# A change to a kernel

A Trainium2 kernel in Tile for eight cores. Each change is traced through the code before it is run; then its result is given, and at the end why.

## The inputs

From the reference program:

~~~python
D_MODEL = 1024
BATCH = 1
SEQ = 512
DEPTH = 1
D_MIX = D_MODEL
D_NSA = D_MIX // 2
D_CONV = D_MIX - D_NSA
HEAD_DIM = 64
N_HEADS = D_NSA // HEAD_DIM
N_KV = 2
REP = N_HEADS // N_KV
KV_W = N_KV * HEAD_DIM
N_GATES = 3 * N_HEADS
D_IN = D_NSA + 6 * KV_W + N_GATES + 3 * D_CONV
L_CMP = 32
S_CMP = 16
L_SLC = 64
N_SEL = 16
WINDOW = 512
Q_BLOCK = 128
CMP_HIDDEN = 256
CONV_W = 3
D_FF = 2816
N_BUCKETS = 32
MAX_DIST = 128
RMS_EPS = 1e-6
NEG = -1e30
FORCE_BONUS = 1e4
kernel_name = "hybrid_nsa_shortconv_convffn_block"
_drawn_inputs = setup_float32
def setup_float32(seed: int = 0) -> dict:
    key = jax.random.key(0)
    ks = jax.random.split(key, 20)
    def nrm(k, shape, scale):
        return jax.random.normal(k, shape, jnp.float32) * scale
    return {
        'x': nrm(ks[0], (BATCH, SEQ, D_MODEL), 1.0),
        'norm_mix_pre': 1.0 + nrm(ks[1], (DEPTH, D_MODEL), 0.05),
        'norm_mix_post': 1.0 + nrm(ks[2], (DEPTH, D_MODEL), 0.05),
        'norm_ffn_pre': 1.0 + nrm(ks[3], (DEPTH, D_MODEL), 0.05),
        'norm_ffn_post': 1.0 + nrm(ks[4], (DEPTH, D_MODEL), 0.05),
        'w_in': nrm(ks[5], (DEPTH, D_MODEL, D_IN), D_MODEL ** -0.5),
        'pe_cmp_k': nrm(ks[6], (DEPTH, L_CMP, HEAD_DIM), 0.5),
        'pe_cmp_v': nrm(ks[7], (DEPTH, L_CMP, HEAD_DIM), 0.5),
        'w_cmp_k1': nrm(ks[8], (DEPTH, L_CMP * HEAD_DIM, CMP_HIDDEN), (L_CMP * HEAD_DIM) ** -0.5),
        'w_cmp_k2': nrm(ks[9], (DEPTH, CMP_HIDDEN, HEAD_DIM), CMP_HIDDEN ** -0.5),
        'w_cmp_v1': nrm(ks[10], (DEPTH, L_CMP * HEAD_DIM, CMP_HIDDEN), (L_CMP * HEAD_DIM) ** -0.5),
        'w_cmp_v2': nrm(ks[11], (DEPTH, CMP_HIDDEN, HEAD_DIM), CMP_HIDDEN ** -0.5),
        'rel_bias': nrm(ks[12], (N_HEADS, N_BUCKETS), 0.5),
        'conv_mix_w': nrm(ks[13], (DEPTH, CONV_W, D_CONV), CONV_W ** -0.5),
        'w_out': nrm(ks[14], (DEPTH, D_MIX, D_MODEL), D_MIX ** -0.5),
        'w_ffn_up': nrm(ks[15], (DEPTH, D_MODEL, 2 * D_FF), D_MODEL ** -0.5),
        'ffn_conv_w': nrm(ks[16], (DEPTH, CONV_W, 2 * D_FF), CONV_W ** -0.5),
        'w_ffn_down': nrm(ks[17], (DEPTH, D_FF, D_MODEL), D_FF ** -0.5),
    }
def setup_float32(seed=0):
    import zlib
    import numpy as np
    out = dict(_drawn_inputs(seed))
    spreads = {}
    factors = {'pe_cmp_k': 3.597}
    for name, (base, spread) in spreads.items():
        noise = np.random.default_rng([zlib.crc32(name.encode()), seed]).standard_normal(out[name].shape)
        drawn = base * np.exp(spread * noise) if base else spread * noise
        out[name] = jnp.asarray(drawn.astype(out[name].dtype))
    for name, factor in factors.items():
        out[name] = (out[name] * factor).astype(out[name].dtype)
    return out
def setup_inputs():
    return {k: jnp.asarray(v).astype(jnp.bfloat16) for k, v in setup_float32(0).items()}
~~~

## The kernel

This version passes the check below. Parts that the changes do not touch are left out, as marked.

~~~python
import math
import ml_dtypes
import numpy as np
from concourse import bass, mybir
from concourse.libnrt import PhysicalAddress
from concourse.replica_groups import logical_to_physical_core_id
BF = mybir.dt.bfloat16
F32 = mybir.dt.float32
ACT = mybir.ActivationFunctionType
ALU = mybir.AluOpType
AX = mybir.AxisListType.X
GROUPS = [list(range(8))]
NEG = -1e30
EPS = 1e-6
NE = 992
NL = 383
D_FF = 2816
QUART = D_FF // 4
NT = 6
def input_shard_spec():
    every = ("core_a", "core_b", "hbm")
    return {
        "rel_bias": (every, None),
        "w_cmp_k1": (None, ("core_b", "hbm"), None),
        "w_cmp_v1": (None, ("core_b", "hbm"), None),
        "pe_cmp_k": (None, ("core_b", "hbm"), None),
        "pe_cmp_v": (None, ("core_b", "hbm"), None),
        "w_ffn_down": (None, ("core_b", "hbm"), None),
        "conv_mix_w": (None, None, every),
    }
def bucket(dist):
    d = np.maximum(dist, 0)
    df = np.maximum(d, 1).astype(np.float64)
    large = 16 + (np.log(df / 16) / math.log(128 / 16) * 16 + 1e-9).astype(np.int64)
    return np.where(d < 16, d, np.minimum(large, 31))
def one_hot_rows():
    dist = np.concatenate([np.arange(NE) - 511, 255 - np.arange(NL)])
    rows = np.zeros((33, NE + NL), np.float32)
    ok = dist >= 0
    rows[bucket(dist), np.arange(dist.size)] = 1.0
    rows[31, :] -= 1.0
    rows[:, ~ok] = 0.0
    rows[32, ~ok] = 1.0
    return rows
def bc(ap, dim, n):
    ap = ap.unsqueeze(dim)
    shape = list(ap.shape)
    shape[dim] = n
    return ap.broadcast_to(shape)
def kernel(tc, ins, outs):
    nc = tc.nc
    V, A, G, T, SP = nc.vector, nc.scalar, nc.gpsimd, nc.tensor, nc.sync
# ... lines 53 to 70 left out
    ):
        def bank(dtype=F32, cols=512, name="bk"):
            return ps.tile([128, cols], dtype, name=name, tag="b", bufs=4)
        def bank_e(dtype=F32, cols=512, name="be"):
            return ps.tile([128, cols], dtype, name=name, tag="e", bufs=4)
        def bank_d(dtype=F32, cols=512, name="bd"):
            return ps.tile([128, cols], dtype, name=name, tag="e", bufs=4)
        x_in = ins["x"]
        xt = [sb.tile([128, 1024], BF, name=f"xt{i}") for i in range(4)]
        cst = sb.tile([128, 385], BF, name="cst")
# ... lines 81 to 83 left out
        oh = sb.tile([33, NE + NL], BF, name="oh")
        gv = sb.tile([35, 128], BF, name="gv")
        tabc = sb.tile([33, 1], BF, name="tabc")
        pe_sb = sb.tile([8, 128], BF, name="pe_sb")
        mk = sb.tile([128, 16], BF, name="mk")
# ... lines 89 to 98 left out
        q4 = pid % 4
        w_in = ins["w_in"]
        wf = sb.tile([128, 8, 4, 128], BF, name="wf")
        wt = sb.tile([128, 8, 141], BF, name="wt")
        V.memset(wt[:, :, 64:65], 0.0)
        w1 = sb.tile([128, 8, 256], BF, name="w1")
        w2 = sb.tile([128, 2, 2, 64], BF, name="w2")
        def cols(c0, n):
            return w_in[0, :, bass.ds(c0, n)].rearrange("(k p) c -> p k c", p=128)
        kvo = grp * 64
        for gi, c0 in ((1, 768), (0, 512)):
# ... lines 110 to 113 left out
        for h, c0 in ((0, 896), (1, 1152)):
# ... lines 115 to 123 left out
        xo = sb.tile([68, 1024], BF, name="xo")
        gb = sb.tile([128, 256], BF, name="gb")
        wo = sb.tile([128, 8, 1024], BF, name="wo")
        wov = ins["w_out"][0].rearrange("(s r p) c -> s p r c", s=2, p=64)
        fcw = sb.tile([3, 2, QUART], BF, name="fcw")
        wup = sb.tile([128, 8, 2, QUART], BF, name="wup")
        wdn = sb.tile([128, NT, 1024], BF, name="wdn")
        wd = ins["w_ffn_down"][0]
        def behind(one, after):
            tc.add_manual_dep(
                one.ins,
                after.ins.name,
                mybir.DependencyInfo(mybir.DependencyClass.Sync, mybir.DependencyReason.DATA),
                reason="bulk loads give way to exchanges",
            )
        own = grp * 8 + q4
        def cmp_loads(after):
            first = SP.dma_start(w1[0:64], ins["w_cmp_k1"][0].rearrange("(l d) h -> d l h", d=64))
            behind(first, after)
            SP.dma_start(w1[64:128], ins["w_cmp_v1"][0].rearrange("(l d) h -> d l h", d=64))
        def more_loads(after):
            first = SP.dma_start(wf[:, :, 3, 0:64], cols(pid * 64 + 2328, 64))
            behind(first, after)
            SP.dma_start(wf[:, :, 3, 64:128], cols(pid * 64 + 1816, 64))
            SP.dma_start(w2[:, 0], ins["w_cmp_k2"][0].rearrange("(r p) d -> p r d", p=128))
            SP.dma_start(w2[:, 1], ins["w_cmp_v2"][0].rearrange("(r p) d -> p r d", p=128))
            SP.dma_start(xo[2:34, :], x_in[0, bass.ds(own * 32, 32), :])
            SP.dma_start(xo[0:2, :], x_in[0, bass.ds(((own + 15) % 16) * 32 + 30, 2), :])
            SP.dma_start(xo[34:68, :], x_in[0, bass.ds(own * 32 + 126, 34), :])
            for cq in range(4):
                SP.dma_start(gb[32 * cq : 32 * cq + 32, :], ins["norm_ffn_post"][0:1, 256 * cq : 256 * cq + 256].broadcast_to([32, 256]))
            bulk = []
            def bulk_dma(dst, src):
                one = SP.dma_start(dst, src)
                if len(bulk) >= 3:
                    behind(one, bulk[-3])
                    bulk.append(one)
            for r in range(0, 8, 2):
                for h in range(2):
                    bulk_dma(wo[64 * h : 64 * h + 64, r : r + 2], wov[h][:, r : r + 2])
            for s in range(2):
                SP.dma_start(fcw[:, s], ins["ffn_conv_w"][0, :, bass.ds(q4 * QUART + s * D_FF, QUART)])
            for a, b in ((0, 352), (352, 704)):
                for s in range(2):
                    for k in (0, 4):
                        bulk_dma(
                            wup[:, k : k + 4, s, a:b],
                            ins["w_ffn_up"][0, k * 128 : k * 128 + 512, bass.ds(q4 * QUART + (s * D_FF + a), b - a)].rearrange(
                                "(k p) c -> p k c", p=128
                            ),
                        )
        gT = sb.tile([128, 28], F32, name="gT")
        onesd = sb.tile([128, 128], BF, name="onesd")
        V.memset(onesd[:], 1.0 / 1024.0)
        wrm = sb.tile([128, 512], BF, name="wrm")
        V.memset(wrm[:], 0.0)
        def warm(n):
            p_w = bank_d(name="p_w")
            for _ in range(n):
                T.matmul(p_w[:], onesd[:], wrm[:], start=True, stop=True)
        epst = sb.tile([128, 1], F32, name="epst")
        V.memset(epst[:], EPS)
        epst8 = sb.tile([1, 8], F32, name="epst8")
        V.memset(epst8[:], EPS)
        tiny = sb.tile([1, 8], F32, name="tiny")
        def rsqrt(dst, ms, scale=1.0):
            A.activation(dst, ms, ACT.Ln, bias=epst[:], scale=scale)
            A.activation(dst, dst, ACT.Exp, scale=-0.5)
        QA = sb.tile([128, 3, 512], BF, name="QA")
        KA = sb.tile([128, 2, 512], BF, name="KA")
        KC = sb.tile([128, 31], BF, name="KC")
        VA = sb.tile([128, 4, 129], BF, name="VA")
        VC = sb.tile([31, 65], BF, name="VC")
        z = sb.tile([128, 516], BF, name="z")
        b_g = sb.tile([128, 514], BF, name="b_g")
# ... lines 199 to 208 left out
        xg = sb.tile([128, 8, 512], BF, name="xg")
        ss = sb.tile([128, 4], F32, name="ss")
        rs = sb.tile([128, 4], F32, name="rs")
        p_xs = {}
        def x_turn(i):
            for hf in range(2):
                p_x = (bank_e if hf else bank)(BF, 1024, "p_x")
                for k in range(4):
                    T.transpose(p_x[:, k * 128 : k * 128 + 128], xt[i][:, (hf * 4 + k) * 128 : (hf * 4 + k) * 128 + 128], ident)
                p_xs[i, hf] = p_x
        def x_square(i):
            junk = wk.tile([128, 1024], BF, name="junk")
            A.activation(junk[:], xt[i][:], ACT.Square, accum_out=ss[:, i : i + 1])
# ... lines 222 to 234 left out
        junk = wk.tile([128, 1024], BF, name="junk")
# ... lines 236 to 239 left out
        for i in range(4):
            x_turn(i)
            x_evac(i, 0)
            x_evac(i, 1)
        def to_quad(cc, pieces):
            for arm in tc.SwitchCoreId([mybir.EngineType.Pool], n=128):
                me = arm.logical % 8
                base = arm.logical - me % 4
                for moves, sem in pieces:
                    sends = []
                    w = 4 // len(moves)
                    for m in range(4):
                        pa = PhysicalAddress.from_phys(logical_to_physical_core_id(base + m), node_id=arm.node_id_4)
                        for j, (src, dst) in enumerate(moves):
                            sends.append(
                                bass.RemoteDMATransfer(
                                    dma_engine_mask=((1 << w) - 1) << (4 * m + w * j),
                                    srcs=[src],
                                    dsts=[bass.Dst(dst(me % 4), rid=pa.rid, pnc=pa.pnc, write_sem=sem.sem)],
                                )
                            )
                    cc.remote_dma_fused(sends)
        mine = bass.ds(q4 * 128, 128)
        ownA = sb.tile([128, 128], BF, name="ownA")
        ownK = sb.tile([128, 128], BF, name="ownK")
        ownV = sb.tile([128, 141], BF, name="ownV")
        allA = sb.tile([128, 4, 128], BF, name="allA")
        allK = sb.tile([128, 4, 128], BF, name="allK")
        allV = sb.tile([128, 4, 141], BF, name="allV")
        lr_sb = sb.tile([1, NE + NL], BF, name="lr_sb")
        for c0 in range(0, NE + NL, 512):
            n = min(512, NE + NL - c0)
            p_l = bank_d(name="p_l")
            T.matmul(p_l[0:1, 0:n], tabc[:], oh[:, c0 : c0 + n], start=True, stop=True)
            A.copy(lr_sb[:, c0 : c0 + n], p_l[0:1, 0:n])
        rsqrt(rs[:], ss[:], 1.0 / 1024.0)
        dg = sb.tile([128, 4, 128], BF, name="dg")
        V.tensor_tensor(dg[:], bc(ident, 1, 4), bc(rs[:], 2, 128), ALU.mult)
        G.memset(QA[64:128], 0.0)
        R = sb.tile([128, 512], BF, name="R")
        def project(gi):
            p = bank(name="p_g")
            for k in range(8):
                T.matmul(p[:], wf[:, k, gi, :], xg[:, k, :], start=(k == 0), stop=(k == 7))
            return p
        W = sb.tile([128, 256], BF, name="W")
        WcT = sb.tile([31, 512], BF, name="WcT")
        lap = lr_sb[:]
        pst = lap.ap[0][0]
        A.dma_start(W[:], bass.AP(lap.tensor, lap.offset + NE, [[pst, 1], [1, 128], [1, 256]]))
        A.dma_start(WcT[:], bass.AP(lap.tensor, lap.offset, [[pst, 1], [16, 31], [1, 512]]))
        for gi, kv in ((1, ownK), (0, ownA)):
            p = bank_e(name="p_kv")
            for k in range(8):
                T.matmul(p[:, 0:128], wf[:, k, gi, :], xg[:, k, mine], start=(k == 0), stop=(k == 7))
            one = V.tensor_copy(kv[:], p[:, 0:128])
        cmp_loads(one)
        p_R = bank_d(name="p_R")
        T.matmul(p_R[:], onesd[:], dg[:].rearrange("p i t -> p (i t)"), start=True, stop=True)
        A.activation(R[:], p_R[:], ACT.Copy, scale=1024.0)
        pq = project(2)
        p = bank_e(name="p_kv")
        for k in range(8):
            T.matmul(p[:, 0:141], xg[:, k, mine], wt[:, k, :], start=(k == 0), stop=(k == 7))
        more_loads(A.copy(ownV[:], p[:, 0:141]))
        V.scalar_tensor_tensor(QA[0:64, 0, :], pq[0:64, :], 0.125, R[0:64, :], ALU.mult, ALU.mult)
        with tc.collective(replica_groups=GROUPS, shared_outs=[allA[:], allK[:], allV[:]], sems=2, stream="kv") as cc:
            to_quad(
                cc,
                [
                    ([(ownK[:], lambda m: allK[:, m]), (ownA[:], lambda m: allA[:, m])], cc.sems[0]),
                    ([(ownV[:], lambda m: allV[:, m])], cc.sems[1]),
                ],
            )
            cc.wait_inc(cc.sems[0], 16, acquire=[allA[:], allK[:]])
            cc.wait_inc(cc.sems[1], 16, acquire=[allV[:]])
        p_pe = bank_d(BF, 1024, "p_pe")
        T.transpose(p_pe[:, 0:8], pe_sb[:], cst[0:8, 0:8])
        peT = sb.tile([128, 8], BF, name="peT")
        A.copy(peT[:], p_pe[:, 0:8])
        p_g2 = bank_d(BF, 1024, "p_g2")
        T.transpose(p_g2[:, 0:27], gv[0:27, :], cst[0:27, 0:27])
        A.copy(gT[:, 8:27], p_g2[:, 8:27])
        gTb = sb.tile([128, 8], BF, name="gTb")
        A.copy(gTb[:], p_g2[:, 16:24])
        g12 = sb.tile([128, 8], F32, name="g12")
        G.tensor_tensor(g12[:], gT[:, 8:16], gT[:, 16:24], ALU.mult)
        cwd = sb.tile([128, 3, 64], BF, name="cwd")
        for j in range(3):
            G.tensor_scalar(cwd[64:128, j, :], cst[64:128, 64:128], gT[64:128, 24 + j : 25 + j], None, ALU.mult)
        mx = sb.tile([128, 4, 3], BF, name="mx")
        def scores(a):
            p_a = {}
            for i in range(4):
                n = 128 * (i + 1)
                if i != 1:
                    p_s = bank(name="p_s")
                o_ap = p_s[:, 128 : 128 + n] if i == 1 else p_s[:, 0:n]
                p_a[i] = o_ap
                T.matmul(o_ap, QA[:, a, i * 128 : i * 128 + 128], KA[:, a, 0:n], start=True, stop=False)
                w0 = 0 if i else 128
                T.matmul(o_ap[:, n - 256 + w0 : n], flip, W[:, w0:256], start=False, stop=True)
            for i in range(4):
                V.reduce_max(mx[:, i, a : a + 1], p_a[i], AX)
        def keys(a):
            lo = slice(64 * a, 64 * a + 64)
            V.tensor_tensor(KA[0:64, a, :], allK[lo].rearrange("p m t -> p (m t)"), R[lo, :], ALU.mult)
        keys(0)
        scores(0)
        kvc = sb.tile([128, 520], BF, name="kvc")
        V.tensor_tensor(kvc[:, 0:512], allA[:].rearrange("p m t -> p (m t)"), R[:], ALU.mult)
        kvp = sb.tile([128, 8, 31], BF, name="kvp")
        V.tensor_tensor(
            kvp[:],
            kvc[:, bass.ds(q4 * 8, 496)].rearrange("p (n l) -> p l n", l=16)[:, 0:8, :],
            bc(peT[:], 2, 31),
            ALU.add,
        )
        keys(1)
        V.tensor_copy(QA[0:64, 1, :], QA[0:64, 0, :])
        G.tensor_copy(QA[0:64, 2, :], QA[0:64, 0, :])
        hq = sb.tile([128, 4, 4, 31], BF, name="hq")
        hs = sb.tile([128, 4, 31], BF, name="hs")
        for s in range(2):
            for hc in range(2):
                p_h = bank_d(name="p_h")
                for l in range(8):
                    T.matmul(
                        p_h[:, 0:31],
                        w1[64 * s : 64 * s + 64, l, hc * 128 : hc * 128 + 128],
                        kvp[64 * s : 64 * s + 64, l, :],
                        start=(l == 0),
                        stop=(l == 7),
                    )
                A.copy(hs[:, 2 * s + hc, :], p_h[:, 0:31])
        with tc.collective(replica_groups=GROUPS, shared_outs=[hq[:]], sems=1, stream="cmp") as cc:
            to_quad(cc, [([(hs[:], lambda m: hq[:, m])], cc.sems[0])])
            cc.wait_inc(cc.sems[0], 16, acquire=[hq[:]])
        V.tensor_tensor(b_g[64:128, 2:514], pq[64:128, :], R[64:128, :], ALU.mult)
        px = project(3)
        x_t = sb.tile([128, 512], BF, name="x_t")
        A.copy(x_t[64:128, :], px[0:64, :])
        c_g = sb.tile([128, 512], BF, name="c_g")
        A.copy(c_g[64:128, :], px[64:128, :])
        R2 = sb.tile([128, 512], BF, name="R2")
        G.tensor_tensor(R2[64:128], R[64:128], R[64:128], ALU.mult)
        G.tensor_tensor(c_g[64:128, :], c_g[64:128, :], R2[64:128, :], ALU.mult)
        G.tensor_tensor(z[64:128, 4:516], c_g[64:128, :], x_t[64:128, :], ALU.mult)
        xTo = sb.tile([128, 8, 68], BF, name="xTo")
        xg2 = sb.tile([128, 8, 68], BF, name="xg2")
        sqx = sb.tile([128, 8, 68], BF, name="sqx")
        msx = sb.tile([128, 68], F32, name="msx")
        twod = sb.tile([128, 128], BF, name="twod")
        G.memset(twod[:], 2.0 / 1024.0)
        mkf = sb.tile([128, 1], F32, name="mkf")
        def own_rows():
            p_xo = bank_e(BF, 1024, "p_xo")
            for k in range(8):
                T.transpose(p_xo[:, k * 68 : k * 68 + 68], xo[:, k * 128 : k * 128 + 128], cst[0:68, 0:68])
            V.tensor_copy(mkf[:], mk[:, 8:9])
            A.copy(xTo[:], p_xo[:, 0:544].rearrange("p (k t) -> p k t", k=8))
            A.activation(xTo[:, :, 0:2], xTo[:, :, 0:2], ACT.Copy, scale=mkf[:])
            G.tensor_tensor(xg2[:], xTo[:], bc(gTb[:], 2, 68), ALU.mult)
            G.tensor_tensor(sqx[:], xTo[:], xTo[:], ALU.mult)
        stg = sb.tile([128, 8, 2, 34], BF, name="stg")
        gl = sb.tile([128, 4, 3], F32, name="gl")
        sg = sb.tile([128, 4, 3], F32, name="sg")
        o_sw = [None] * 4
        pts = {}
        def values_in():
            V.tensor_tensor(VA[:], allV[:, :, 0:129], bc(rs[:], 2, 129), ALU.mult)
            V.memset(VA[:, :, 64:65], 1.0)
            V.tensor_tensor(gl[:], allV[:, :, bass.ds(q4 * 3 + 129, 3)], bc(rs[:], 2, 3), ALU.mult)
        def gates():
            V.tensor_scalar(gl[:], gl[:], -80.0, None, ALU.max)
            A.activation(sg[:], gl[:], ACT.Exp, scale=-1.0)
            V.tensor_scalar(sg[:], sg[:], 1.0, None, ALU.add)
            V.reciprocal(sg[:], sg[:])
            V.tensor_scalar(sg[:, 0, 0:1], sg[:, 0, 0:1], cst[:, 256:257], None, ALU.mult)
        def maxes(a):
            p_m = bank_e(BF, 1024, name="p_m")
            for i in range(4):
                T.transpose(p_m[64:65, i * 128 : i * 128 + 128], mx[:, i, a : a + 1], ident)
            A.mul(QA[64:65, a, :], p_m[64:65, 0:512], -1.0)
        def probs(a, *tiles):
            p_t = bank_e(name="p_t")
            pt = wk.tile([128, 512], BF, name="pt", bufs=4)
            c0 = 0
            for i in tiles:
                for jj in range(i + 1):
                    o_ap = p_t[:, c0 : c0 + 128]
                    near = jj >= i - 1
                    T.matmul(o_ap, KA[:, a, jj * 128 : jj * 128 + 128], QA[:, a, i * 128 : i * 128 + 128], start=True, stop=not near)
                    if near:
                        w0 = (jj - i + 1) * 128
                        T.matmul(o_ap, W[:, w0 : w0 + 128], flip, start=False, stop=True)
                    pts[i, a, jj] = pt[:, c0 : c0 + 128]
                    c0 += 128
            A.activation(pt[:, 0:c0], p_t[:, 0:c0], ACT.Exp)
        p_os = {}
        def values(a, *tiles):
            if a not in p_os:
                p_os[a] = bank(name="p_o")
            for i in tiles:
                for jj in range(i + 1):
                    T.matmul(p_os[a][:, i * 65 : i * 65 + 65], pts[i, a, jj], VA[:, jj, 64 * a : 64 * a + 65], start=(jj == 0), stop=(jj == i))
        ofs = {}
        def gated(a, p_o):
            pv = p_o[:, 0:260].rearrange("p (i d) -> p i d", i=4)
            rc = sb.tile([128, 4], F32, name=f"rc{a}")
            one, v0 = (0, 1) if a == 1 else (64, 0)
            V.reciprocal(rc[:], pv[:, :, one])
            V.tensor_tensor(rc[:], rc[:], sg[:, :, (a + 1) % 3], ALU.mult)
            ofs[a] = sb.tile([128, 4, 64], BF, name=f"of{a}")
            V.tensor_tensor(ofs[a][:], pv[:, :, v0 : v0 + 64], bc(rc[:], 2, 64), ALU.mult)
        p_ot = {}
        def mix(a, start, stop):
            for tt in range(2):
                if start:
                    p_ot[tt] = bank_d(name=f"p_ot{tt}")
                for g in range(2):
                    i = 2 * g + tt
                    o = g * 130
                    if i == 0:
                        if start:
                            T.matmul(p_ot[tt][0:64, 0:2], ofs[a][:, 0, :], wrm[:, 0:2], start=True, stop=False)
                    else:
                        T.matmul(p_ot[tt][0:64, o : o + 2], ofs[a][:, i - 1, :], ident[:, 126:128], start=start and g == 0, stop=False)
                    T.matmul(p_ot[tt][0:64, o + 2 : o + 130], ofs[a][:, i, :], ident, start=False, stop=stop and g == 1)
        he = sb.tile([128, 4, 31], BF, name="he")
        def cmp_hidden():
            p_hq = bank_e(name="p_hq")
            for m in range(4):
                T.matmul(p_hq[:, 0:124], ident, hq[:, m].rearrange("p a n -> p (a n)"), start=(m == 0), stop=(m == 3))
            th = sb.tile([128, 124], F32, name="th")
            A.activation(th[:], p_hq[:, 0:124], ACT.Square)
            V.tensor_scalar(th[:], th[:], 0.044715, 1.0, ALU.mult, ALU.add)
            V.tensor_tensor(th[:], p_hq[:, 0:124], th[:], ALU.mult)
            V.tensor_scalar(th[:], th[:], -48.0, None, ALU.max)
            return p_hq, th
        def cmp_exp(hidden):
            A.activation(hidden[1][:], hidden[1][:], ACT.Exp, scale=-2.0 * math.sqrt(2.0 / math.pi))
        def cmp_gelu(hidden):
            p_hq, th = hidden
            hf = he[:].rearrange("p a n -> p (a n)")
            V.tensor_scalar(th[:], th[:], 1.0, None, ALU.add)
            V.reciprocal(th[:], th[:])
            V.tensor_tensor(hf, th[:], p_hq[:, 0:124], ALU.mult)
        def cmp_kv():
            p_kc = bank_e(name="p_kc")
            for hc in range(2):
                T.matmul(p_kc[0:64, 0:31], w2[:, 0, hc, :], he[:, hc, :], start=(hc == 0), stop=(hc == 1))
            V.tensor_copy(KC[0:64, :], p_kc[0:64, 0:31])
            p_vc = bank_e(name="p_vc")
            for hc in range(2):
                T.matmul(p_vc[0:31, 0:64], he[:, 2 + hc, :], w2[:, 1, hc, :], start=(hc == 0), stop=(hc == 1))
            V.tensor_copy(VC[:, 0:64], p_vc[0:31, 0:64])
        def cmp_scores():
            p_s = bank(name="p_sc")
            for i in range(4):
                o_ap = p_s[:, i * 31 : i * 31 + 31]
                T.matmul(o_ap, QA[:, 2, i * 128 : i * 128 + 128], KC[:], start=True, stop=False)
                T.matmul(o_ap, WcT[:, i * 128 : i * 128 + 128], flip31, start=False, stop=True)
            V.reduce_max(mx[:, :, 2], p_s[:, 0:124].rearrange("p (i n) -> p i n", i=4), AX)
        pc = sb.tile([31, 512], BF, name="pc")
        def cmp_probs():
            p_t = bank_e(name="p_tc")
            T.matmul(p_t[0:31, :], KC[:], QA[:, 2, :], start=True, stop=False)
            T.matmul(p_t[0:31, :], flip31, WcT[:], start=False, stop=True)
            A.activation(pc[:], p_t[0:31, :], ACT.Exp)
        def cmp_values():
            p_oc = bank(name="p_oc")
            pv = p_oc[:, 0:260].rearrange("p (i d) -> p i d", i=4)
            for i in range(4):
                T.matmul(pv[:, i, :], pc[:, i * 128 : i * 128 + 128], VC[:], start=True, stop=True)
            return p_oc
        def windows(ap, g_step):
            st = ap.ap[-1][0]
            return bass.AP(ap.tensor, ap.offset, [list(ap.ap[0]), [g_step * st, 2], [32 * st, 4], [st, 34]])
        ev = sb.tile([128, 8, 68], BF, name="ev")
        def exchange(lo, stream):
            with tc.collective(replica_groups=GROUPS, shared_outs=[ev[lo : lo + 64]], sems=1, stream=stream) as cc:
                (recv,) = cc.sems
                inc = cc.remote_dma_broadcast_einops(
                    ev[lo : lo + 64], stg[lo : lo + 64].rearrange("p s t w -> p s (t w)"), remote_sem=recv, rearrange="R p S f -> S p R f"
                )
                cc.wait_inc(recv, inc, acquire=[ev[lo : lo + 64]])
        def conv():
            for tt in range(2):
                p_z = bank_e(name="p_z")
                for g in range(2):
                    t0 = 256 * g + 128 * tt
                    for j in range(3):
                        T.matmul(
                            p_z[64:128, g * 130 : g * 130 + 130],
                            cwd[64:128, j, :],
                            z[64:128, t0 + j : t0 + j + 130],
                            start=(j == 0),
                            stop=(j == 2),
                        )
                V.tensor_tensor(
                    stg[64:128, :, tt, :].rearrange("p (g m) w -> p g m w", g=2),
                    windows(p_z[64:128, :], 130),
                    windows(b_g[64:128, 128 * tt :], 256),
                    ALU.mult,
                )
            exchange(64, "cv")
        fw = sb.tile([128, 2, NT, 4], F32, name="fw")
        def conv_weights():
            p = bank(BF, 1024, "p_fw")
            for s in range(2):
                for c in range(5):
                    o = (s * NT + c) * 4
                    T.transpose(p[:, o : o + 3], fcw[:, s, c * 128 : c * 128 + 128], cst[0:3, 0:3])
                T.transpose(p[64 * s : 64 * s + 64, 20:23], fcw[:, s, 640:704], cst[0:3, 0:3])
            V.tensor_copy(fw[:, 0, 5, 0:3], p[:, 20:23])
            V.tensor_copy(fw[:, :, 0:5, 0:3], p[:, 0 : 8 * NT].rearrange("p (s c t) -> p s c t", s=2, t=4)[:, :, 0:5, 0:3])
        maxes(0)
        scores(1)
        values_in()
        gates()
        probs(0, 0, 1)
        probs(0, 2)
        hidden = cmp_hidden()
        cmp_exp(hidden)
        cmp_gelu(hidden)
        probs(0, 3)
        maxes(1)
        own_rows()
        cmp_kv()
        values(0, 0, 1)
        values(0, 2)
        probs(1, 0, 1)
        cmp_scores()
        probs(1, 2)
        values(0, 3)
        maxes(2)
        gated(0, p_os[0])
        probs(1, 3)
        conv()
        cmp_probs()
        values(1, 0, 1)
        values(1, 2)
        mix(0, True, False)
        values(1, 3)
        p_oc = cmp_values()
        gated(1, p_os[1])
        gated(2, p_oc)
        warm(1)
        mix(1, False, False)
        mix(2, False, True)
        V.tensor_copy(stg[0:64, :, 0, :].rearrange("p (g m) w -> p g m w", g=2), windows(p_ot[0][0:64, :], 130))
        A.copy(stg[0:64, :, 1, :].rearrange("p (g m) w -> p g m w", g=2), windows(p_ot[1][0:64, :], 130))
        exchange(0, "ao")
        p_c = bank_d(name="p_c")
        for f in range(8):
            T.matmul(p_c[:, 0:68], onesd[:], sqx[:, f, :], start=(f == 0), stop=(f == 7))
        A.copy(msx[:], p_c[:, 0:68])
        conv_weights()
        warm(4)
        def late_weights(after):
            for a in range(6):
                lo = 64 if a == 5 else 0
                one = SP.dma_start(wdn[lo:128, a], wd[a * 128 : a * 128 + 128 - lo, :])
                behind(one, after)
        yg = sb.tile([128, 8, 68], BF, name="yg")
        yg2 = sb.tile([128, 8, 68], BF, name="yg2")
        sq = sb.tile([128, 8, 68], BF, name="sq")
        sqg = sb.tile([128, 8, 68], BF, name="sqg")
        yx = sb.tile([128, 8, 68], BF, name="yx")
        for q in range(4):
            p = bank(name="p_y")
            pq = p[:, 0:136].rearrange("p (f t) -> p f t", f=2)
            fs2 = slice(2 * q, 2 * q + 2)
            for f in range(2):
                fo = (2 * q + f) * 128
                for r in range(8):
                    T.matmul(pq[:, f, :], wo[:, r, fo : fo + 128], ev[:, r, :], start=(r == 0), stop=(r == 7))
            one = A.activation(sq[:, fs2], pq, ACT.Square)
            if q == 0:
                late_weights(one)
            V.tensor_tensor(yg[:, fs2], pq, bc(gT[:, 8 + 2 * q : 10 + 2 * q], 2, 68), ALU.mult)
            V.tensor_tensor(yx[:, fs2], yg[:, fs2], xTo[:, fs2], ALU.mult)
            A.activation(sqg[:, fs2], yg[:, fs2], ACT.Square)
            V.tensor_tensor(yg2[:, fs2], pq, bc(g12[:, fs2], 2, 68), ALU.mult)
        p_ms = bank_d(name="p_ms")
        for f in range(8):
            T.matmul(p_ms[:, 0:68], onesd[:], sq[:, f, :], start=(f == 0), stop=(f == 7))
        p_ab = bank_d(name="p_ab")
        for f in range(8):
            T.matmul(p_ab[:, 0:68], onesd[:], sqg[:, f, :], start=(f == 0), stop=(f == 7))
        for f in range(8):
            T.matmul(p_ab[:, 68:136], twod[:], yx[:, f, :], start=(f == 0), stop=(f == 7))
        ry = sb.tile([128, 68], F32, name="ry")
        rsqrt(ry[:], p_ms[:, 0:68])
        warm(16)
        x2 = sb.tile([128, 8, 68], BF, name="x2")
        x2g = sb.tile([128, 8, 68], BF, name="x2g")
        xa = sb.tile([128, 2, 4, 4, 68], BF, name="xa")
        r2 = sb.tile([128, 68], F32, name="r2")
        V.tensor_tensor(r2[:], p_ab[:, 0:68], ry[:], ALU.mult)
        V.tensor_tensor(r2[:], r2[:], p_ab[:, 68:136], ALU.add)
        V.tensor_tensor(r2[:], r2[:], ry[:], ALU.mult)
        V.tensor_tensor(r2[:], r2[:], msx[:], ALU.add)
        V.tensor_scalar(r2[:], r2[:], 0.0, None, ALU.max)
        rsqrt(r2[:], r2[:])
        A.activation(tiny[:], r2[0:1, 0:8], ACT.Gelu_apprx_tanh)
        for h in range(2):
            hs_ = slice(4 * h, 4 * h + 4)
            V.tensor_tensor(x2g[:, hs_], yg2[:, hs_], bc(ry[:], 1, 4), ALU.mult)
            V.tensor_tensor(x2g[:, hs_], x2g[:, hs_], xg2[:, hs_], ALU.add)
            V.tensor_tensor(x2g[:, hs_], x2g[:, hs_], bc(r2[:], 1, 4), ALU.mult)
        with tc.collective(replica_groups=GROUPS, shared_outs=[xa[:]], sems=2, stream="quad") as cc:
            to_quad(cc, [([(x2g[:, 4 * h : 4 * h + 4], lambda m, h=h: xa[:, h, m])], cc.sems[h]) for h in range(2)])
            for h in range(2):
                cc.wait_inc(cc.sems[h], 16, acquire=[xa[:, h]])
        p_d = {}
        acts = []
        wmix = sb.tile([128, 8, 128], BF, name="wmix")
        G.tensor_copy(wmix[:].rearrange("p k (s c) -> p k s c", s=2), wup[:, :, :, 640:704])
        pairm = sb.tile([128, 128], F32, name="pairm")
        G.tensor_copy(pairm[:], cst[:, 128:256])
        def down(tt, c):
            lo = 64 if c == 5 else 0
            for h in range(2):
                if c == 0:
                    p_d[tt, h] = bank_e(name=f"p_d{tt}{h}")
                T.matmul(
                    p_d[tt, h][:],
                    acts[c][lo:128, tt * 128 : tt * 128 + 128],
                    wdn[lo:128, c, h * 512 : h * 512 + 512],
                    start=(c == 0),
                    stop=(c == NT - 1),
                )
        us, ts = {}, {}
        def up(c, s):
            p = bank(name="p_u")
            pu = p[:, 0:272].rearrange("p (m t) -> p m t", m=4)
            for k in range(8):
                lhs = wup[:, k, s, c * 128 : c * 128 + 128] if c < 5 else wmix[:, k, :]
                T.matmul(pu, lhs, xa[:, k // 4, :, k % 4, :], start=(k == 0), stop=(k == 7))
            u = p[:, 0:272].rearrange("p (m w) -> p m w", w=34)
            t = wk.tile([128, 8, 32], F32, name="t", bufs=4)
            A.activation(t[:], u[:, :, 2:34], ACT.Copy, scale=fw[:, s, c, 2:3])
            us[c, s], ts[c, s] = u, t
        def taps(c, s):
# ... lines 686 to 689 left out
            if s == 0 and c < 5:
                ge = wk.tile([128, 4, 2, 32], F32, name="ge", bufs=2)
# ... lines 692 to 694 left out
            ac = sb.tile([128, 256], BF, name=f"ac{c}")
# ... lines 696 to 698 left out
            else:
                ge = wk.tile([128, 4, 2, 32], F32, name="ge", bufs=2)
# ... lines 701 to 703 left out
        xw = sb.tile([128, 2, 256], BF, name="xw")
        def residual():
            p = bank_e(BF, 1024, "p_xr")
            for tt in range(2):
                for f in range(8):
                    lo = 32 * (f // 2)
                    o = tt * 256 + (f % 2) * 128
                    T.transpose(p[lo : lo + 32, o : o + 128], x2[:, f, tt * 34 + 2 : tt * 34 + 34], ident, tile_position=(0, lo))
            A.copy(xw[:], p[:, 0:512].rearrange("p (t c) -> p t c", t=2))
# ... lines 713 to 735 left out
        for tt in range(2):
            yd = sb.tile([128, 1024], BF, name=f"yd{tt}")
# ... lines 738 to 740 left out
            rcvs.append(sb.tile([128, 4, 256], BF, name=f"rcv{tt}"))
        A.preload_act_table_set("natural_log_exp_and_others")
        with tc.collective(replica_groups=GROUPS, shared_outs=[r[:] for r in rcvs], sems=2, stream="red") as cc:
# ... lines 744 to 766 left out
            for tt in range(2):
                cc.wait_inc(cc.sems[tt], 16, acquire=[rcvs[tt][:]])
        warm(4)
        for tt in range(2):
# ... lines 771 to 774 left out
            fs = sb.tile([128, 1], F32, name=f"fs{tt}")
            junk2 = wk.tile([128, 256], BF, name="junk2")
            A.activation(junk2[:], p_fs[0][:, 0:256], ACT.Square, accum_out=fs[:])
            yf = wk.tile([128, 256], F32, name="yf")
# ... lines 779 to 781 left out
            fr = sb.tile([128, 1], F32, name=f"fr{tt}")
            rsqrt(fr[:], p_q[:, 0:1])
            fin = sb.tile([128, 256], BF, name=f"fin{tt}")
            V.scalar_tensor_tensor(fin[:], yf[:], fr[:], xw[:, tt, :], ALU.mult, ALU.add)
            fins.append(fin)
        with tc.collective(replica_groups=GROUPS, shared_outs=[allf], sems=2, stream="out") as cc:
            for arm in tc.SwitchCoreId([mybir.EngineType.Pool, mybir.EngineType.SP, mybir.EngineType.Activation], n=128):
# ... lines 789 to 810 left out
                if me == 0:
                    for tt in range(2):
                        cc.wait_inc(cc.sems[tt], 96, acquire=[allf[:, tt]])
                        for h in range(2):
                            r0 = 256 * h + 128 * tt
                            (A if h else SP).dma_start(out[0, r0 : r0 + 128, :], allf[:, tt, h, :])
~~~

## The check

Each version is built for the chip and then run in the instruction-level simulator with its race detector on. The run must end, and the outputs must be finite and agree with the reference within bounds. A version can fail by a data race, a semaphore race, a deadlock, NaN or inf, wrong values, a read of memory that it has not written, or a refusal by the build. The simulator fills memory that was never written with NaN and refuses most reads of bytes that still belong to an earlier tile. Tile gives a tile its slot at its first write; tiles of one tag take their slots in the order in which the code first writes them, while other ready work may be reordered; a deadlock over slots is found when the kernel is built. The race detector takes semaphore waits and drains, with what follows from them, as order. Queue order serves between TensorE's matmuls and transposes, except in the row-tile case below; on another engine it does not order a compute instruction's write after an earlier compute instruction's read, whatever the distance. It also counts as data races, when nothing orders them, two engines on one PSUM bank and 32-partition quadrant, reads included; two matmuls from different row tiles of one tiling mode into one bank and quadrant; and two Pool instructions in which different Q7 cores both read or both write the same 16 partitions, the cores being counted from each operand's start partition. A wait on an engine's compute instruction covers its earlier compute instructions. Most reads of SBUF or PSUM bytes last written under another tensor's name are refused, padding included.

## Change 1, to the kernel above

~~~diff
--- before.py
+++ after.py
@@ -157,21 +157,22 @@
                 one = SP.dma_start(dst, src)
                 if len(bulk) >= 3:
                     behind(one, bulk[-3])
-                    bulk.append(one)
+                bulk.append(one)
             for r in range(0, 8, 2):
                 for h in range(2):
                     bulk_dma(wo[64 * h : 64 * h + 64, r : r + 2], wov[h][:, r : r + 2])
             for s in range(2):
                 SP.dma_start(fcw[:, s], ins["ffn_conv_w"][0, :, bass.ds(q4 * QUART + s * D_FF, QUART)])
-            for a, b in ((0, 352), (352, 704)):
-                for s in range(2):
-                    for k in (0, 4):
-                        bulk_dma(
-                            wup[:, k : k + 4, s, a:b],
-                            ins["w_ffn_up"][0, k * 128 : k * 128 + 512, bass.ds(q4 * QUART + (s * D_FF + a), b - a)].rearrange(
-                                "(k p) c -> p k c", p=128
-                            ),
-                        )
+            for n in range(3):
+                up_load(n, bulk_dma)
+        def up_load(n, issue):
+            c0, sd, k = 352 * (n // 4), n // 2 % 2, 4 * (n % 2)
+            return issue(
+                wup[:, k : k + 4, sd, c0 : c0 + 352],
+                ins["w_ffn_up"][0, k * 128 : k * 128 + 512, bass.ds(q4 * QUART + (sd * D_FF + c0), 352)].rearrange(
+                    "(k p) c -> p k c", p=128
+                ),
+            )
         gT = sb.tile([128, 28], F32, name="gT")
         onesd = sb.tile([128, 128], BF, name="onesd")
         V.memset(onesd[:], 1.0 / 1024.0)
@@ -183,8 +184,8 @@
                 T.matmul(p_w[:], onesd[:], wrm[:], start=True, stop=True)
         epst = sb.tile([128, 1], F32, name="epst")
         V.memset(epst[:], EPS)
-        epst8 = sb.tile([1, 8], F32, name="epst8")
-        V.memset(epst8[:], EPS)
+        one1 = sb.tile([128, 1], F32, name="one1")
+        V.memset(one1[:], 1.0)
         tiny = sb.tile([1, 8], F32, name="tiny")
         def rsqrt(dst, ms, scale=1.0):
             A.activation(dst, ms, ACT.Ln, bias=epst[:], scale=scale)
@@ -267,11 +268,12 @@
         allK = sb.tile([128, 4, 128], BF, name="allK")
         allV = sb.tile([128, 4, 141], BF, name="allV")
         lr_sb = sb.tile([1, NE + NL], BF, name="lr_sb")
+        p_ls = []
         for c0 in range(0, NE + NL, 512):
             n = min(512, NE + NL - c0)
             p_l = bank_d(name="p_l")
             T.matmul(p_l[0:1, 0:n], tabc[:], oh[:, c0 : c0 + n], start=True, stop=True)
-            A.copy(lr_sb[:, c0 : c0 + n], p_l[0:1, 0:n])
+            p_ls.append((c0, n, p_l))
         rsqrt(rs[:], ss[:], 1.0 / 1024.0)
         dg = sb.tile([128, 4, 128], BF, name="dg")
         V.tensor_tensor(dg[:], bc(ident, 1, 4), bc(rs[:], 2, 128), ALU.mult)
@@ -282,6 +284,8 @@
             for k in range(8):
                 T.matmul(p[:], wf[:, k, gi, :], xg[:, k, :], start=(k == 0), stop=(k == 7))
             return p
+        for c0, n, p_l in p_ls:
+            A.copy(lr_sb[:, c0 : c0 + n], p_l[0:1, 0:n])
         W = sb.tile([128, 256], BF, name="W")
         WcT = sb.tile([31, 512], BF, name="WcT")
         lap = lr_sb[:]
@@ -294,23 +298,21 @@
                 T.matmul(p[:, 0:128], wf[:, k, gi, :], xg[:, k, mine], start=(k == 0), stop=(k == 7))
             one = V.tensor_copy(kv[:], p[:, 0:128])
         cmp_loads(one)
-        p_R = bank_d(name="p_R")
-        T.matmul(p_R[:], onesd[:], dg[:].rearrange("p i t -> p (i t)"), start=True, stop=True)
-        A.activation(R[:], p_R[:], ACT.Copy, scale=1024.0)
-        pq = project(2)
+        pq = bank(name="p_g")
+        for k in range(8):
+            if k == 4:
+                p_R = bank_d(name="p_R")
+                T.matmul(p_R[:], onesd[:], dg[:].rearrange("p i t -> p (i t)"), start=True, stop=True)
+                A.activation(R[:], p_R[:], ACT.Copy, scale=1024.0)
+            T.matmul(pq[:], wf[:, k, 2, :], xg[:, k, :], start=(k == 0), stop=(k == 7))
         p = bank_e(name="p_kv")
         for k in range(8):
             T.matmul(p[:, 0:141], xg[:, k, mine], wt[:, k, :], start=(k == 0), stop=(k == 7))
         more_loads(A.copy(ownV[:], p[:, 0:141]))
         V.scalar_tensor_tensor(QA[0:64, 0, :], pq[0:64, :], 0.125, R[0:64, :], ALU.mult, ALU.mult)
         with tc.collective(replica_groups=GROUPS, shared_outs=[allA[:], allK[:], allV[:]], sems=2, stream="kv") as cc:
-            to_quad(
-                cc,
-                [
-                    ([(ownK[:], lambda m: allK[:, m]), (ownA[:], lambda m: allA[:, m])], cc.sems[0]),
-                    ([(ownV[:], lambda m: allV[:, m])], cc.sems[1]),
-                ],
-            )
+            to_quad(cc, [([(ownK[:], lambda m: allK[:, m]), (ownA[:], lambda m: allA[:, m])], cc.sems[0])])
+            to_quad(cc, [([(ownV[:], lambda m: allV[:, m])], cc.sems[1])])
             cc.wait_inc(cc.sems[0], 16, acquire=[allA[:], allK[:]])
             cc.wait_inc(cc.sems[1], 16, acquire=[allV[:]])
         p_pe = bank_d(BF, 1024, "p_pe")
@@ -328,6 +330,7 @@
         for j in range(3):
             G.tensor_scalar(cwd[64:128, j, :], cst[64:128, 64:128], gT[64:128, 24 + j : 25 + j], None, ALU.mult)
         mx = sb.tile([128, 4, 3], BF, name="mx")
+        p_ss = {}
         def scores(a):
             p_a = {}
             for i in range(4):
@@ -339,8 +342,10 @@
                 T.matmul(o_ap, QA[:, a, i * 128 : i * 128 + 128], KA[:, a, 0:n], start=True, stop=False)
                 w0 = 0 if i else 128
                 T.matmul(o_ap[:, n - 256 + w0 : n], flip, W[:, w0:256], start=False, stop=True)
+            p_ss[a] = p_a
+        def smax(a):
             for i in range(4):
-                V.reduce_max(mx[:, i, a : a + 1], p_a[i], AX)
+                V.reduce_max(mx[:, i, a : a + 1], p_ss[a][i], AX)
         def keys(a):
             lo = slice(64 * a, 64 * a + 64)
             V.tensor_tensor(KA[0:64, a, :], allK[lo].rearrange("p m t -> p (m t)"), R[lo, :], ALU.mult)
@@ -356,35 +361,26 @@
             ALU.add,
         )
         keys(1)
-        V.tensor_copy(QA[0:64, 1, :], QA[0:64, 0, :])
-        G.tensor_copy(QA[0:64, 2, :], QA[0:64, 0, :])
+        smax(0)
+        A.copy(QA[0:64, 1, :], QA[0:64, 0, :])
+        A.copy(b_g[64:128, 2:514], pq[64:128, :])
         hq = sb.tile([128, 4, 4, 31], BF, name="hq")
         hs = sb.tile([128, 4, 31], BF, name="hs")
         for s in range(2):
+            p_h = bank_d(name="p_h")
             for hc in range(2):
-                p_h = bank_d(name="p_h")
                 for l in range(8):
                     T.matmul(
-                        p_h[:, 0:31],
+                        p_h[:, 31 * hc : 31 * hc + 31],
                         w1[64 * s : 64 * s + 64, l, hc * 128 : hc * 128 + 128],
                         kvp[64 * s : 64 * s + 64, l, :],
                         start=(l == 0),
                         stop=(l == 7),
                     )
-                A.copy(hs[:, 2 * s + hc, :], p_h[:, 0:31])
+            A.copy(hs[:, 2 * s : 2 * s + 2].rearrange("p a n -> p (a n)"), p_h[:, 0:62])
         with tc.collective(replica_groups=GROUPS, shared_outs=[hq[:]], sems=1, stream="cmp") as cc:
             to_quad(cc, [([(hs[:], lambda m: hq[:, m])], cc.sems[0])])
             cc.wait_inc(cc.sems[0], 16, acquire=[hq[:]])
-        V.tensor_tensor(b_g[64:128, 2:514], pq[64:128, :], R[64:128, :], ALU.mult)
-        px = project(3)
-        x_t = sb.tile([128, 512], BF, name="x_t")
-        A.copy(x_t[64:128, :], px[0:64, :])
-        c_g = sb.tile([128, 512], BF, name="c_g")
-        A.copy(c_g[64:128, :], px[64:128, :])
-        R2 = sb.tile([128, 512], BF, name="R2")
-        G.tensor_tensor(R2[64:128], R[64:128], R[64:128], ALU.mult)
-        G.tensor_tensor(c_g[64:128, :], c_g[64:128, :], R2[64:128, :], ALU.mult)
-        G.tensor_tensor(z[64:128, 4:516], c_g[64:128, :], x_t[64:128, :], ALU.mult)
         xTo = sb.tile([128, 8, 68], BF, name="xTo")
         xg2 = sb.tile([128, 8, 68], BF, name="xg2")
         sqx = sb.tile([128, 8, 68], BF, name="sqx")
@@ -407,8 +403,8 @@
         o_sw = [None] * 4
         pts = {}
         def values_in():
-            V.tensor_tensor(VA[:], allV[:, :, 0:129], bc(rs[:], 2, 129), ALU.mult)
-            V.memset(VA[:, :, 64:65], 1.0)
+            G.tensor_tensor(VA[:], allV[:, :, 0:129], bc(rs[:], 2, 129), ALU.mult)
+            G.memset(VA[:, :, 64:65], 1.0)
             V.tensor_tensor(gl[:], allV[:, :, bass.ds(q4 * 3 + 129, 3)], bc(rs[:], 2, 3), ALU.mult)
         def gates():
             V.tensor_scalar(gl[:], gl[:], -80.0, None, ALU.max)
@@ -423,7 +419,7 @@
             A.mul(QA[64:65, a, :], p_m[64:65, 0:512], -1.0)
         def probs(a, *tiles):
             p_t = bank_e(name="p_t")
-            pt = wk.tile([128, 512], BF, name="pt", bufs=4)
+            pt = wk.tile([128, 512], BF, name="pt", bufs=6)
             c0 = 0
             for i in tiles:
                 for jj in range(i + 1):
@@ -472,9 +468,8 @@
             for m in range(4):
                 T.matmul(p_hq[:, 0:124], ident, hq[:, m].rearrange("p a n -> p (a n)"), start=(m == 0), stop=(m == 3))
             th = sb.tile([128, 124], F32, name="th")
-            A.activation(th[:], p_hq[:, 0:124], ACT.Square)
-            V.tensor_scalar(th[:], th[:], 0.044715, 1.0, ALU.mult, ALU.add)
-            V.tensor_tensor(th[:], p_hq[:, 0:124], th[:], ALU.mult)
+            A.activation(th[:], p_hq[:, 0:124], ACT.Square, scale=math.sqrt(0.044715))
+            V.scalar_tensor_tensor(th[:], th[:], 1.0, p_hq[:, 0:124], ALU.add, ALU.mult)
             V.tensor_scalar(th[:], th[:], -48.0, None, ALU.max)
             return p_hq, th
         def cmp_exp(hidden):
@@ -482,8 +477,8 @@
         def cmp_gelu(hidden):
             p_hq, th = hidden
             hf = he[:].rearrange("p a n -> p (a n)")
-            V.tensor_scalar(th[:], th[:], 1.0, None, ALU.add)
-            V.reciprocal(th[:], th[:])
+            A.activation(th[:], th[:], ACT.Ln, bias=one1[:])
+            A.activation(th[:], th[:], ACT.Exp, scale=-1.0)
             V.tensor_tensor(hf, th[:], p_hq[:, 0:124], ALU.mult)
         def cmp_kv():
             p_kc = bank_e(name="p_kc")
@@ -554,54 +549,66 @@
                 T.transpose(p[64 * s : 64 * s + 64, 20:23], fcw[:, s, 640:704], cst[0:3, 0:3])
             V.tensor_copy(fw[:, 0, 5, 0:3], p[:, 20:23])
             V.tensor_copy(fw[:, :, 0:5, 0:3], p[:, 0 : 8 * NT].rearrange("p (s c t) -> p s c t", s=2, t=4)[:, :, 0:5, 0:3])
+        x_t = sb.tile([128, 512], BF, name="x_t")
+        c_g = sb.tile([128, 512], BF, name="c_g")
+        G.tensor_tensor(b_g[64:128, 2:514], b_g[64:128, 2:514], R[64:128, :], ALU.mult)
+        G.tensor_copy(QA[0:64, 2, :], QA[0:64, 0, :])
+        def project3(k0):
+            for k in range(k0, k0 + 4):
+                T.matmul(px[:], wf[:, k, 3, :], xg[:, k, :], start=(k == 0), stop=(k == 7))
+        values_in()
+        scores(1)
         maxes(0)
-        scores(1)
-        values_in()
-        gates()
+        smax(1)
         probs(0, 0, 1)
         probs(0, 2)
+        probs(0, 3)
+        px = bank_e(name="p_g")
+        project3(0)
+        maxes(1)
         hidden = cmp_hidden()
+        project3(4)
         cmp_exp(hidden)
+        V.tensor_tensor(c_g[64:128, :], px[64:128, :], R[64:128, :], ALU.mult)
+        probs(1, 0, 1)
         cmp_gelu(hidden)
-        probs(0, 3)
-        maxes(1)
-        own_rows()
+        V.tensor_tensor(x_t[64:128, :], px[0:64, :], R[0:64, :], ALU.mult)
+        G.tensor_tensor(z[64:128, 4:516], c_g[64:128, :], x_t[64:128, :], ALU.mult)
+        probs(1, 2)
+        gates()
         cmp_kv()
+        cmp_scores()
+        probs(1, 3)
         values(0, 0, 1)
         values(0, 2)
-        probs(1, 0, 1)
-        cmp_scores()
-        probs(1, 2)
+        maxes(2)
         values(0, 3)
-        maxes(2)
+        cmp_probs()
         gated(0, p_os[0])
-        probs(1, 3)
+        values(1, 0, 1)
         conv()
-        cmp_probs()
-        values(1, 0, 1)
         values(1, 2)
+        values(1, 3)
+        own_rows()
         mix(0, True, False)
-        values(1, 3)
+        gated(1, p_os[1])
         p_oc = cmp_values()
-        gated(1, p_os[1])
+        mix(1, False, False)
         gated(2, p_oc)
-        warm(1)
-        mix(1, False, False)
         mix(2, False, True)
         V.tensor_copy(stg[0:64, :, 0, :].rearrange("p (g m) w -> p g m w", g=2), windows(p_ot[0][0:64, :], 130))
-        A.copy(stg[0:64, :, 1, :].rearrange("p (g m) w -> p g m w", g=2), windows(p_ot[1][0:64, :], 130))
+        sent = A.copy(stg[0:64, :, 1, :].rearrange("p (g m) w -> p g m w", g=2), windows(p_ot[1][0:64, :], 130))
         exchange(0, "ao")
+        for n in range(3, 8):
+            one = up_load(n, SP.dma_start)
+            if n == 3:
+                behind(one, sent)
         p_c = bank_d(name="p_c")
         for f in range(8):
             T.matmul(p_c[:, 0:68], onesd[:], sqx[:, f, :], start=(f == 0), stop=(f == 7))
         A.copy(msx[:], p_c[:, 0:68])
         conv_weights()
         warm(4)
-        def late_weights(after):
-            for a in range(6):
-                lo = 64 if a == 5 else 0
-                one = SP.dma_start(wdn[lo:128, a], wd[a * 128 : a * 128 + 128 - lo, :])
-                behind(one, after)
         yg = sb.tile([128, 8, 68], BF, name="yg")
         yg2 = sb.tile([128, 8, 68], BF, name="yg2")
         sq = sb.tile([128, 8, 68], BF, name="sq")
@@ -615,9 +622,7 @@
                 fo = (2 * q + f) * 128
                 for r in range(8):
                     T.matmul(pq[:, f, :], wo[:, r, fo : fo + 128], ev[:, r, :], start=(r == 0), stop=(r == 7))
-            one = A.activation(sq[:, fs2], pq, ACT.Square)
-            if q == 0:
-                late_weights(one)
+            A.activation(sq[:, fs2], pq, ACT.Square)
             V.tensor_tensor(yg[:, fs2], pq, bc(gT[:, 8 + 2 * q : 10 + 2 * q], 2, 68), ALU.mult)
             V.tensor_tensor(yx[:, fs2], yg[:, fs2], xTo[:, fs2], ALU.mult)
             A.activation(sqg[:, fs2], yg[:, fs2], ACT.Square)
@@ -648,7 +653,12 @@
             hs_ = slice(4 * h, 4 * h + 4)
             V.tensor_tensor(x2g[:, hs_], yg2[:, hs_], bc(ry[:], 1, 4), ALU.mult)
             V.tensor_tensor(x2g[:, hs_], x2g[:, hs_], xg2[:, hs_], ALU.add)
-            V.tensor_tensor(x2g[:, hs_], x2g[:, hs_], bc(r2[:], 1, 4), ALU.mult)
+            sent = V.tensor_tensor(x2g[:, hs_], x2g[:, hs_], bc(r2[:], 1, 4), ALU.mult)
+        for a in range(6):
+            lo = 64 if a == 5 else 0
+            one = SP.dma_start(wdn[lo:128, a], wd[a * 128 : a * 128 + 128 - lo, :])
+            if a == 0:
+                behind(one, sent)
         with tc.collective(replica_groups=GROUPS, shared_outs=[xa[:]], sems=2, stream="quad") as cc:
             to_quad(cc, [([(x2g[:, 4 * h : 4 * h + 4], lambda m, h=h: xa[:, h, m])], cc.sems[h]) for h in range(2)])
             for h in range(2):
~~~

### Trace

1. The hunks, in order.
 - `bulk.append(one)` leaves the `if`, so the chaining becomes live. Only three `wup` chunks stay in `more_loads`, through `up_load`.
 - `epst8` becomes `one1` [128,1] F32.
 - The three `p_l` tiles (tag "e") are copied after `rsqrt`, `dg` and a memset.
 - `p_R` (tag "e") is written between k=3 and k=4 of `pq` (tag "b").
 - The kv collective calls `to_quad` twice.
 - `scores` splits into `scores` and `smax`.
 - The `QA` slice 1 copy goes to ScalarE, and `b_g` becomes a raw copy scaled later on Pool.
 - `p_h` holds both hc groups.
 - `px` moves to tag "e", in two halves; `R2` goes.
 - `VA` moves to Pool; `pt` gets bufs=6.
 - The gelu is rewritten with Ln and Exp.
 - The attention calls are reordered, and `warm(1)` goes.
 - `wup` chunks 3..7 and `wdn` are loaded later in the code, the first load of each gated on `sent`.

2. Do the loads still cover `wup`? n=0 gives (c0,sd,k)=(0,0,0), n=2 gives (0,1,0), n=3 gives (0,1,4), n=4 gives (352,0,0), n=7 gives (352,1,4). These are the old eight chunks, each once: 0..2 early and 3..7 later. `up_load` is defined before `more_loads` is called. `bulk_dma` returns None, but its result is unused there; `SP.dma_start` returns the instruction that `behind` takes. `wmix` reads `wup` further down the code.

3. Can the chained loads hang? The fourth bulk load finds len 3 and waits for the first, `bulk[-3]`; the last of the 11 waits for the eighth. Every edge points backwards. Chunk n=3 waits for the `stg` copy, which needs none of chunks 3..7. The first `wdn` load waits for the last `x2g`, which needs `wo` and `ev` but no `wdn`. An order lost among later `wdn` loads would be harmless, since each writes its own slice once. No cycle.

4. `p_l`: 1375 columns give c0=0, 512, 1024, so three "e" tiles are open against 4 slots. No "e" tile is first written before their copies. W and WcT read `lr_sb` by DMA after those copies in code order.

5. `pq` and `p_R`: does p_R's `start=True` disturb the open `pq` group? It clears bits in its own bank; "b" and "e" tiles are separate live tiles. k=4 onward accumulates where k=0 set the bits. `R` gets written before `QA[0:64, 0, :]` reads it.

6. kv semaphores: on sems[0] each of four senders gives a destination two moves with a mask two engines wide, 4*(2+2)=16. On sems[1] w=4, so 4*4=16. Both match `wait_inc(..., 16)`. Both calls stay inside the same collective before the waits, with the same sources and destinations; only the switch block is split. Two switch blocks in one collective is new structure, but no count changes.

7. "b" slots: `pq` plus `scores(0)`, where i=0 and i=1 share a bank, makes 1+3=4. `scores(1)` needs three more. Is anything released by then? `smax(0)` and `A.copy(b_g...)` are both written earlier and need no slot. Next come `p_sc`, `p_o` for a=0, `p_o` for a=1 and `p_oc`; `smax(1)` has freed the score banks, and `gated` frees the values. No wait circle here.

8. "e" order from the new list: p_m, p_t, p_t, p_t, px, p_m, p_hq, p_t, p_t, p_kc, p_vc, p_t, p_m, p_tc, p_z, p_z, p_xo, p_ot0, p_ot1. `px` is held until `x_t`, and `p_hq` until `cmp_gelu`; two slots remain in between. px's release needs `project3(4)` and two VectorE reads; p_hq's needs ScalarE and VectorE work on `th`. The intervening p_t and p_m are drained by ScalarE. At the end p_ot0 and p_ot1 are held with two slots spare. `px` is closed by `G.tensor_tensor(z...)`'s inputs.

9. `pt`: three `probs` per a, six tiles, and `values(0, 0, 1)` follows the sixth. With 4 slots this would stall; `bufs=6` covers it. The growth is 2 KiB, against 1 KiB freed by `R2`.

10. `p_h`: hc=1's first matmul clears the bank's bits after hc=0 finished. The Trainium skill's PSUM page says bits, not data, are cleared, so columns 0:31 survive. s=0 uses rows 0-63 and s=1 rows 64-127; do they share a bank? No: `p_h` is allocated per s, and a reused slot follows a ScalarE read. The copy moves 62 columns to two adjacent 31-wide rows of `hs`.

11. Row 64 of `QA`: scores need it zero, probabilities need minus the maximum. `scores(0)` precedes `maxes(0)`, and `scores(1)` uses slice 1, written later by `maxes(1)`. `cmp_scores` precedes `maxes(2)`, and `cmp_probs` follows it. The slice 2 copy on Pool precedes `cmp_scores`. `mx` columns are each reduced before being transposed.

12. Convolution values: old z was c*R²*x; new `c_g`=c*R and `x_t`=x*R, the same product. `x_t` reads `px[0:64]` with `R[0:64]` and writes 64:128; R is equal on all partitions because `onesd` is constant. One input is PSUM, so the two-SBUF-input hazard does not arise. `b_g` is rounded to bf16 before scaling, a small error. `b_g` and z are written before `conv()`.

13. Pool legality: the `b_g`, `VA` and `QA` operands are all SBUF. Q7 cores: `b_g` starts at 64 on all operands; `VA` covers 0..127 in both the multiply and the memset, so the same core writes the same partitions. `b_g` followed by `VA` puts different cores on partitions 64-79, but on different tensors: `b_g` and R against `VA`, `allV` and `rs`. No shared bytes result. Tile's dependency tracking covers VA's write after write and the TensorE read.

14. Gelu: Square with scale sqrt(0.044715) gives 0.044715x²; `scalar_tensor_tensor` gives (that+1)*x with one PSUM input. Exp, then Ln(th+1), then Exp(-) yields 1/(1+th). Overflow? The clamp at -48 bounds the exponent near 76.6, so th is about 2e33, finite. `one1` is memset on all 128 partitions. Accuracy of Ln that far out is not stated by the Trainium skill.

15. Gates and tails: `gl` is written in `values_in`, `sg` in `gates()`, before `gated(0)`. `own_rows` now runs later, yet before `p_c` reads `sqx` and before `xTo` is used. The order of collectives stays cv, then ao. `epst8` and `R2` have no printed use left; unprinted lines cannot be checked.

16. No fault was met. The riskiest new access is `px`, held open across `maxes(1)` and `cmp_hidden` in tag "e"; it closes with the `x_t` multiply. The remaining doubt is the split switch and unprinted uses of removed names. Expected: the version passes.

Verdict before the run: it passes the check (chance of passing: 82 in 100).

### Result

The version passed the check.

## Why change 1 passed

A near version deadlocked:

~~~text
concourse.bass_interp.DeadlockException: Deadlock detected!
Tile pt_933 (needed by I-939, InstActivation from kernel.py::434) is waiting for a slot of tag 'pt' (without tag= or offset=, a tile's tag is its name) of pool 'wk' (bufs=4); all of that tag's slots are held by pt_867, pt_876, pt_884, pt_919.
If the tiles on a line above must be live at the same time, raise bufs= for their tag or give some of them another tag.
Core 0, ins I-941, InstActivation from kernel.py::411 deadlocked waiting for instruction I-939, InstActivation from kernel.py::434 to start in instruction I-941
[cut]
~~~

From that version to this one:

~~~diff
--- before.py
+++ after.py
@@ -420,5 +420,5 @@
         def probs(a, *tiles):
             p_t = bank_e(name="p_t")
-            pt = wk.tile([128, 512], BF, name="pt", bufs=4)
+            pt = wk.tile([128, 512], BF, name="pt", bufs=6)
             c0 = 0
             for i in tiles:
~~~

The place that broke in the near version was tag `pt`. The new order writes `probs(0, 0, 1)`, `probs(0, 2)`, `probs(0, 3)`, `probs(1, 0, 1)`, `probs(1, 2)` and `probs(1, 3)` before the first reader, `values(0, 0, 1)`. Each call opens one `pt`, and a slot is freed only by the `values` matmuls that read it. Six tiles are therefore live at once, and `pt = wk.tile([128, 512], BF, name="pt", bufs=6)` gives them six slots.

The near version differs only in `bufs=4`. Its message shows the fifth tile, `pt_933`, waiting while `pt_867`, `pt_876`, `pt_884` and `pt_919` hold all four slots. I-939 is likely the Exp of `probs(1, 2)`. I-941, likely the Exp in `gates()`, comes next on ScalarE and waits for I-939 to start. The first holder's reader, `values(0, 0, 1)`, comes later in the code. By code order the way to it likely runs through I-941: `gates()` has VectorE work that needs its result, the `KC` copy of `cmp_kv` follows on VectorE, and `cmp_scores`, which stands before `values(0, 0, 1)` on TensorE, reads `KC`. The rest of the cycle is cut from the message.

The rule, from the message and from the code's slot order: tiles of one tag that must be live together need at least that many `bufs`. In the old order `values(0, 0, 1)` and `values(0, 2)` stood before `probs(1, 0, 1)`, so four sufficed.

On a chip. No chip run of this version is shown, and a pass in the simulator leaves that open.

The trace in hindsight. Step 9 decided it: six tiles before `values(0, 0, 1)`, and "With 4 slots this would stall"; the near run confirms this. Its sum also recounts: two extra 1 KiB tiles, against 1 KiB for `R2`.

Step 8's list agrees with the code: three `p_t` stand before `px` and six in all, and `px` and `p_hq` together leave two of four slots. Step 13 clears `b_g` against `VA` by distinct bytes, but the check names the same 16 partitions, not bytes; the pass shows that no race was reported there, and the printed text does not say what orders the two.

The pass settles the doubts of steps 6 and 16 about the split `to_quad`, and of steps 15 and 16 about removed `epst8` and `R2`; those two rested on left-out lines. Step 16 named `px` as riskiest; the near run shows `pt` failing.

To carry over. When calls are reordered so that producers of one tag move ahead of their first reader, count the tiles of that tag written before the reader that frees the first one, and compare the count with `bufs`.
